# A change to a kernel

A Trainium2 kernel in raw Bass. Each change is traced through the code before it is run; then its result is given, and at the end why.

## The inputs

From the reference program:

~~~python
D_MODEL = 1024
BATCH = 1
SEQ = 512
DEPTH = 1
DEC_BATCH = 8
DEC_SEQ = 4
PAST_LEN = 4096
PAGE_SIZE = 128
D_RNN = D_MODEL
N_LRU_BLOCKS = 16
LRU_BLOCK = D_RNN // N_LRU_BLOCKS
LRU_CONV_W = 4
LRU_C = 8.0
D_CONV = D_MODEL
CONF_CONV_W = 31
N_EXPERTS = 16
N_GROUPS = 4
EXPERTS_PER_GROUP = N_EXPERTS // N_GROUPS
TOP_K = 2
D_EXPERT = D_MODEL // 2
N_IN = 2 * D_RNN + 2 * D_CONV + 2 * D_MODEL
SPLITS = [D_RNN, 2 * D_RNN, 2 * D_RNN + D_CONV, 2 * D_RNN + 2 * D_CONV, 2 * D_RNN + 2 * D_CONV + D_MODEL]
RMS_EPS = 1e-6
LN_EPS = 1e-5
kernel_name = 'hawk_conformer_moe_adaln_step'
~~~

The reference program's inputs, by name, type and shape:

~~~text
x_prompt: float32 [1, 512, 1024]
x_sample: float32 [8, 4, 1024]
state_lru_h: float32 [1, 8, 1024]
state_lru_conv: float32 [1, 8, 3, 1024]
state_conf_conv: float32 [1, 8, 30, 1024]
c_prompt: float32 [1, 1024]
c_sample: float32 [8, 1024]
w_ada: float32 [1, 1024, 6144]
b_ada: float32 [1, 6144]
g_mix: float32 [1, 1024]
g_ffn: float32 [1, 1024]
w_in: float32 [1, 1024, 6144]
b_in: float32 [1, 6144]
lru_conv_w: float32 [1, 4, 1024]
lru_conv_b: float32 [1, 1024]
lru_wa: float32 [1, 16, 64, 64]
lru_ba: float32 [1, 1024]
lru_wx: float32 [1, 16, 64, 64]
lru_bx: float32 [1, 1024]
lru_lambda: float32 [1, 1024]
w_lru_o: float32 [1, 1024, 1024]
conf_conv_w: float32 [1, 31, 1024]
conf_conv_b: float32 [1, 1024]
conf_ln_g: float32 [1, 1024]
conf_ln_b: float32 [1, 1024]
w_conf_o: float32 [1, 1024, 1024]
w_out: float32 [1, 1024, 1024]
w_router: float32 [1024, 16]
b_router: float32 [16]
w_gate: float32 [1, 16, 1024, 512]
w_up: float32 [1, 16, 1024, 512]
w_down: float32 [1, 16, 512, 1024]
g_final: float32 [1024]
~~~

## The kernel

This version passes the check below. Parts that the changes do not touch are left out, as marked.

~~~python
from contextlib import ExitStack
import concourse.bass as bass
from concourse import mybir
F32 = mybir.dt.float32
BF16 = mybir.dt.bfloat16
I32 = mybir.dt.int32
ALU = mybir.AluOpType
ACT = mybir.ActivationFunctionType
AX = mybir.AxisListType.X
P = 128
D = 1024
KC = D // P
TP = 512
NS, TS = 8, 4
TSAMP = NS * TS
T = TP + TSAMP
HALF = T // 2
NSEQ = 1 + NS
TILES = [P, P, P, P, TSAMP]
NT = len(TILES)
GC = 4
GW = GC * P
W3, W30 = 3, 30
NE, NG, EG = 16, 4, 4
DE = D // 2
CAP = P
MORE = (T - 1) // P
MAX_OVER = 2 * T * 4 // (4 * P + 1)
RMS_EPS, LN_EPS = 1e-6, 1e-5
assert MORE == 4
R_LCONV, R_H0, R_CW, R_LW = 0, 24, 32, 63
R_CB, R_LNG, R_LNB, R_BA, R_BX, R_LAM, R_GMIX, R_LB, R_BIN = 67, 68, 69, 70, 71, 72, 73, 74, 75
NVEC = 81
G_U, G_GATE, G_CA, G_CB, G_BL, G_BC = 0, 2, 4, 6, 8, 10
def weight_stream():
    s = [("ada", g) for g in range(4)]
    s += [("in", g) for g in (G_CA, G_CB, G_CA + 1, G_CB + 1, G_U, G_U + 1)]
    s += [("ada", g) for g in range(4, 12)]
    s += [("in", G_GATE), ("in", G_GATE + 1)]
    s += [("in", G_BC), ("co", 0), ("in", G_BC + 1), ("co", 1)]
    s += [("in", G_BL), ("lo", 0), ("in", G_BL + 1), ("lo", 1)]
    s += [("wo", 0), ("wo", 1)]
    return s
def build(nc, a):
    stream = weight_stream()
    NSTREAM = len(stream)
    RING = 3
    assert NSTREAM % RING == 0
    with ExitStack() as ctx:
        def sb(name, shape, dt=F32):
            return ctx.enter_context(nc.sbuf_tensor(name, shape, dt))
        def sem(name):
            return ctx.enter_context(nc.semaphore(name))
        ring_a = sb("ring_a", [P, RING * KC * GW])
        region_c = sb("region_c", [P, 13080])
        region_b = sb("region_b", [P, 12288])
        region_d = sb("region_d", [P, 8704])
        region_e = sb("region_e", [P, 2176])
        def carve(region, at, dims):
            n = 1
            for d in dims:
                n *= d
            v = region[:, at:at + n]
            if len(dims) == 2:
                return v.rearrange("p (a b) -> p a b", a=dims[0])
            if len(dims) == 3:
                return v.rearrange("p (a b c) -> p a b c", a=dims[0], b=dims[1])
            return v
        wslot = [carve(ring_a, s * KC * GW, (KC, GW)) for s in range(RING)]
        xt = carve(region_c, 0, (NT, D))
        mod1 = carve(region_c, 5120, (4 * GW,))
        mod2 = carve(region_c, KC * T, (8 * GW,))
        dc = carve(region_c, 0, (KC, T))
        z = carve(region_c, KC * T, (KC, T))
        u = carve(region_c, 2 * KC * T, (KC, W3 + T))
        merged = carve(region_c, 2 * KC * T, (KC, T))
        hm = carve(region_b, 0, (KC, T))
        glu = carve(region_b, 4352, (KC, W30 + T))
        glu_s = region_b[:, 8944:8944 + KC * NS * (W30 + TS)].rearrange(
            "p (k s t) -> p k s t", k=KC, s=NS)
        sg = carve(region_b, 11120, (2, T))
        ln_mean = carve(region_b, 4352, (T,))
        ln_rstd = carve(region_b, 4352 + T, (T,))
        ln_sq = carve(region_b, 4352 + 2 * T, (2, T))
        x1 = carve(region_b, 4352, (NT, D))
        gt1_bc = carve(region_b, 0, (2, D))
        g2_bc = carve(region_b, 2 * D, (2, D))
        sh2_bc = carve(region_b, 9472, (2, D))
        vec = carve(region_d, 0, (D,))
        sconf = carve(region_d, D, (2, D))
        crow = carve(region_d, 3 * D, (D,))
        xc = carve(region_d, 0, (GC, T))
        tt = carve(region_d, GC * T, (GC, T))
        ii = carve(region_d, 2 * GC * T, (GC, T))
        rec = carve(region_d, 3 * GC * T, (GC, T))
        hf = carve(region_d, 0, (2, D))
        hft = carve(region_d, 2 * D, (2, KC, P))
        xg = carve(region_d, 0, (2, D))
        xgt = carve(region_d, 2 * D, (KC, P))
        act_g = carve(region_d, 3 * D, (DE,))
        act_t = carve(region_d, 3 * D + DE, (DE // P, P))
        yb = carve(region_d, 4 * D, (2, D))
        gt2_bc = carve(region_d, 6 * D, (2, D))
        last_h = carve(region_d, 0, (D,))
        prod = carve(region_e, 0, (TS, NS, 31))
        bg = carve(region_e, 0, (GC, T))
        u_s = region_e[:, 1728:2176].rearrange("p (k s t) -> p k s t", k=KC, s=NS)
        last_glu = carve(region_e, 0, (D,))
        last_u = carve(region_e, D, (D,))
        gffn_bc = carve(region_e, 0, (D,))
        gfin_bc = carve(region_e, D, (D,))
        ya = carve(ring_a, 0, (2, D))
        yc = carve(ring_a, 2 * D, (2, D))
        yo = carve(ring_a, 4 * D, (2, D))
        junk = carve(ring_a, 6 * D, (D,))
        regs = (ring_a, region_c)
        wg = [carve(r, 0, (KC, DE)) for r in regs]
        wu = [carve(r, 4096, (KC, DE)) for r in regs]
        wd = [carve(r, 8192, (DE // P, D)) for r in regs]
        ident = sb("ident", [P, P])
        ones = sb("ones", [P, P])
        tri = sb("tri", [P, P])
        rt = sb("rt", [P, KC, NVEC])
        sct = sb("sct", [P, KC, NSEQ])
        gate_w = [sb("wa_bd", [P, KC, P]), sb("wx_bd", [P, KC, P])]
        hlast = sb("hlast", [P, KC, 1 + TSAMP])
        modt = sb("modt", [P, 2 * KC, NSEQ])
        amod = sb("amod", [P, KC, NSEQ])
        sp4 = sb("sp4", [P, KC])
        spt = sb("spt", [P, 4, KC])
        ssq = sb("ssq", [P, NT])
        rstd = sb("rstd", [P, NT])
        nt1 = sb("nt1", [P, NT])
        eps_ln = sb("eps_ln", [P, 1])
        hst = sb("hst", [P, 2, GC * NS])
        iota_e = sb("iota_e", [P, NE])
        grp_e = sb("grp_e", [P, NE])
        iota_g = sb("iota_g", [P, NG])
        base_e = sb("base_e", [P, NE])
        slot_row = sb("slot_row", [P, P], BF16)
        tokid = sb("tokid", [P, NT, 2], BF16)
        valid = sb("valid", [P, NT])
        wr = sb("wr", [P, KC, NE])
        br = sb("br", [P, NE])
        zero_row = region_e[:, 0:D]
        iota_tmp = region_d[:, 8192:8192 + P].bitcast(I32)
        ps = ctx.enter_context(nc.psum_tensor("ps", [P, 8, 512], F32))
        mod_scr = nc.dram_tensor("mod_scr", (NSEQ, 6 * D), F32, kind="Internal").ap()
        hf_scr = nc.dram_tensor("hf_scr", (T, D), F32, kind="Internal").ap()
        y_scr = nc.dram_tensor("y_scr", ((NE + MAX_OVER) * CAP, D), F32, kind="Internal").ap()
        rb = region_b[:, 2 * D:2 * D + 8 * NT * NE].rearrange("p (j t e) -> p j t e", j=8, t=NT)
        lg, pr, m16, oh1, oh2, key, r6, r7 = (rb[:, j] for j in range(8))
        rank = lg
        rs = sb("rs", [P, 12, NT])
        gsb = region_b[:, 2 * D + 640:2 * D + 740].rearrange("p (j t g) -> p j t g", j=5, t=NT)
        selb = region_b[:, 2 * D + 740:2 * D + 820].rearrange("p (t e) -> p t e", t=NT)
        w12 = sb("w12", [P, 2, NT])
        slot_i = sb("slot_i", [P, 2, NT], I32)
        mb = region_e[:, 0:NT * P].bitcast(BF16).rearrange("p (s t r) -> p s t r", s=2, t=NT)
        idx_f = sb("idx_f", [P, 2, 2])
        idx_i = sb("idx_i", [P, NE], I32)
        cnt = sb("cnt", [P, NE])
        ovf = region_b[:, 3 * D:3 * D + NE * MORE].rearrange("p (e j) -> p e j", j=MORE)
        ovr = region_b[:, 3 * D + 64:3 * D + 64 + 3 * NE * MORE].rearrange("p (a c) -> p a c", a=3)
        ovi = sb("ovi", [P, NE * MORE])
        ovm = region_e[:, 0:2 * MAX_OVER * NE * MORE].rearrange("p (j k c) -> p j k c", j=2, k=MAX_OVER)
        ovk = sb("ovk", [P, MAX_OVER])
        ovt_f = sb("ovt_f", [P, 3, MAX_OVER])
        ovt = sb("ovt", [P, 1 + MAX_OVER], I32)
        ov4 = sb("ov4", [P, NE])
        ovkey = sb("ovkey", [P, NT])
        w_full = [sem(f"w_full{s}") for s in range(RING)]
        ada_ps = sem("ada_ps")
        crow_in = sem("crow_in")
        vec_in = sem("vec_in")
        sconf_in = sem("sconf_in")
        bd_in = sem("bd_in")
        bd_zero = sem("bd_zero")
        x_in = sem("x_in")
        bias_in = sem("bias_in")
        bias2_in = sem("bias2_in")
        ada_act = sem("ada_act")
        ssq_clear = sem("ssq_clear")
        x1_half = sem("x1_half")
        idx_cp = sem("idx_cp")
        ov_key = sem("ov_key")
        slot_ok = sem("slot_ok")
        y_clear = sem("y_clear")
        zero_ok = sem("zero_ok")
        consts = sem("consts")
        pool_step = sem("pool_step")
        dve_step = sem("dve_step")
        act_step = sem("act_step")
        csilu = sem("csilu")
        c_tr = sem("c_tr")
        sct_ok = sem("sct_ok")
        vec_tr = sem("vec_tr")
        rt_ok = sem("rt_ok")
        sconf_tr = sem("sconf_tr")
        sconf_ok = sem("sconf_ok")
        ada_ok = sem("ada_ok")
        modt_tr = sem("modt_tr")
        modt_ok = sem("modt_ok")
        xn_ok = sem("xn_ok")
        ssq_ok = sem("ssq_ok")
        rms_ask = sem("rms_ask")
        rms_sqrt = sem("rms_sqrt")
        rstd_ok = sem("rstd_ok")
        x_tr = sem("x_tr")
        hm_dve = sem("hm_dve")
        hm_act = sem("hm_act")
        pairs = sem("pairs")
        pair_act = sem("pair_act")
        pair_dve = sem("pair_dve")
        conv_new = sem("conv_new")
        prod_ok = sem("prod_ok")
        prod_used = sem("prod_used")
        conv_ok = sem("conv_ok")
        dc_ok = sem("dc_ok")
        us_ok = sem("us_ok")
        xc_ok = sem("xc_ok")
        sp_exp = sem("sp_exp")
        sp_ask = sem("sp_ask")
        sp_ok = sem("sp_ok")
        t_ok = sem("t_ok")
        i_ok = sem("i_ok")
        t_copied = sem("t_copied")
        sqrt_ok = sem("sqrt_ok")
        z_ok = sem("z_ok")
        last_tr = sem("last_tr")
        last_sb = sem("last_sb")
        mean_ok = sem("mean_ok")
        cent_ok = sem("cent_ok")
        sq_ok = sem("sq_ok")
        sq_used = sem("sq_used")
        sd_ok = sem("sd_ok")
        ln_ok = sem("ln_ok")
        sn_ok = sem("sn_ok")
        merged_ok = sem("merged_ok")
        mod_store = sem("mod_store")
        bc_in = sem("bc_in")
        x1_in = sem("x1_in")
        out_ps = sem("out_ps")
        x1_ok = sem("x1_ok")
        hf_dve = sem("hf_dve")
        hf_sum = sem("hf_sum")
        hf_store = [sem(f"hf_store{s}") for s in range(2)]
        hft_tr = sem("hft_tr")
        hft_act = sem("hft_act")
        hft_dve = sem("hft_dve")
        lg_ps = sem("lg_ps")
        lg_ok = sem("lg_ok")
        exp_ask = sem("exp_ask")
        exp_ok = sem("exp_ok")
        sel_ok = sem("sel_ok")
        rank_ps = sem("rank_ps")
        mb_ok = sem("mb_ok")
        idx_ps = sem("idx_ps")
        idx_ok = sem("idx_ok")
        ov_ok = sem("ov_ok")
        wg_full = [sem(f"wg_full{s}") for s in range(2)]
        wu_full = [sem(f"wu_full{s}") for s in range(2)]
        wd_full = [sem(f"wd_full{s}") for s in range(2)]
        xg_full = [sem(f"xg_full{s}") for s in range(2)]
        xgt_ps = sem("xgt_ps")
        xgt_act = sem("xgt_act")
        xgt_dve = sem("xgt_dve")
        gate_ps = sem("gate_ps")
        up_ps = sem("up_ps")
        silu_ok = sem("silu_ok")
        h_ok = sem("h_ok")
        ht_ps = sem("ht_ps")
# ... lines 273 to 291 left out
        def cols(w, g):
            return w[0].rearrange("(k p) n -> p k n", p=P)[:, :, g * GW:(g + 1) * GW]
# ... lines 294 to 300 left out
        def x_rows(t):
            return x_s if t == NT - 1 else x_p[t * P:(t + 1) * P, :]
# ... lines 303 to 316 left out
        def used(eng, n):
            kind, g = stream[n]
            if kind == "ada":
                eng.wait_ge(ada_ps, g + 1)
            elif kind == "wo":
                eng.wait_ge(out_ps, NT * (g + 1))
            else:
                eng.wait_ge(pairs, place[(kind, g, GC - 1)] + 1)
        def pair(n):
            return ps[:, 2 * (n % 2):2 * (n % 2) + 2, 0:HALF]
        def drained(eng, n):
            if n < 0:
                return
            if by_act[n]:
                eng.wait_ge(pair_act, sum(by_act[:n + 1]))
            else:
                eng.wait_ge(pair_dve, n + 1 - sum(by_act[:n + 1]))
        def two(v):
            return v.rearrange("p (h t) -> p h t", h=2)
        def seqs(v):
            return v.rearrange("p (s t) -> p s t", s=NS)
        class Chain:
            def __init__(self, eng, s):
                self.eng, self.s, self.n = eng, s, 0
            def do(self, ins):
                ins.then_inc(self.s, 1)
                self.n += 1
                return ins
            def wait(self):
                self.eng.wait_ge(self.s, self.n)
            def link(self, ins):
                self.do(ins)
                self.wait()
        LAST_DMAS = (1 + NS) + (1 + NS) + 2
        block = ctx.enter_context(nc.Block())
        @block.sync
        def _(sp):
            sp.dma_start(crow[0:1, :], a["c_prompt"]).then_inc(crow_in, 16)
            sp.dma_start(crow[1:NSEQ, :], a["c_sample"]).then_inc(crow_in, 16)
            def load(n):
                if n >= RING:
                    used(sp, n - RING)
                kind, g = stream[n]
                sp.dma_start(wslot[n % RING], source[kind](g)).then_inc(w_full[n % RING], 16)
# ... lines 361 to 405 left out
            def spread(dst, j):
                src = mod_scr[:, j * D:(j + 1) * D]
                sp.dma_start(dst[:, 0, :], src[0:1, :].to_broadcast([P, D])).then_inc(bc_in, 16)
                sp.dma_start(dst[0:TSAMP, 1, :], src[1:NSEQ, :].unsqueeze(1).to_broadcast([NS, TS, D]))\
                  .then_inc(bc_in, 16)
# ... lines 411 to 425 left out
            def load_expert(e, s, used):
                for w, src, full, q in ((wg, a["w_gate"], wg_full, gate_ps), (wu, a["w_up"], wu_full, up_ps),
                                        (wd, a["w_down"], wd_full, y_ps)):
                    if used is not None:
                        sp.wait_ge(q, used)
                    sp.dma_start(w[s], src[0, bass.ds(e, 1)].rearrange("e (k p) n -> p (e k) n", p=P))\
                      .then_inc(full[s], 16)
            used(sp, NSTREAM - 2)
# ... lines 434 to 445 left out
            with sp.If(n_over > 0):
                with sp.Fori(0, n_over) as k:
                    e = sp.value_load(ovt[0:1, bass.ds(k, 1)], min_val=0, max_val=NE - 1)
                    sp.wait_ge(ov_st, k * 16)
                    for w, src in ((wg, a["w_gate"]), (wu, a["w_up"]), (wd, a["w_down"])):
                        sp.dma_start(w[0], src[0, bass.ds(e, 1)].rearrange("e (k p) n -> p (e k) n", p=P))\
                          .then_inc(ov_w, 16)
            with sp.Else():
                sp.nop()
            for t in range(NT):
                sp.wait_ge(fin_ok, t + 1)
                dst = a["yp"][0, t * P:(t + 1) * P, :] if t < NT - 1 else a["ys"].rearrange("s t d -> (s t) d")
                sp.dma_start(dst, yo[0:TILES[t], t % 2, :]).then_inc(y_out[t % 2], 16)
            sp.wait_ge(y_out[0], 16 * 3)
            sp.wait_ge(y_out[1], 16 * 2)
            sp.wait_ge(outs_done, 16)
            sp.wait_ge(last_out, 16 * LAST_DMAS)
        @block.gpsimd
        def _(pool):
            g = nc.gpsimd
            ch = Chain(pool, pool_step)
            ch.do(g.memset(ident[:, :], 0.0))
            ch.do(g.memset(tri[:, :], 0.0))
            ch.wait()
            g.affine_select(out=ident[:, :], in_=ident[:, :], compare_op=ALU.not_equal, fill=1.0,
                            base=0, pattern=[[-1, P]], channel_multiplier=1).then_inc(consts, 1)
            g.affine_select(out=tri[:, :], in_=tri[:, :], compare_op=ALU.is_ge, fill=1.0,
                            base=0, pattern=[[-1, P]], channel_multiplier=1).then_inc(consts, 1)
            g.memset(ones[:, :], 1.0).then_inc(consts, 1)
            for w in gate_w:
                g.memset(w[:, :, :], 0.0).then_inc(bd_zero, 1)
            g.memset(zero_row, 0.0).then_inc(zero_ok, 1)
            def table(dst, pattern, n, cm=0, base=0):
                r = dst.shape[0]
                ch.link(g.iota(iota_tmp[0:r, 0:n], pattern=pattern, base=base, channel_multiplier=cm))
                ch.link(g.tensor_copy(dst, iota_tmp[0:r, 0:n]))
            table(iota_e[:, :], [[1, NE]], NE)
            table(grp_e[:, :], [[1, NG], [0, EG]], NE)
            table(iota_g[:, :], [[1, NG]], NG)
            table(base_e[:, :], [[CAP, NE]], NE)
            table(slot_row[:, :], [[1, P]], P)
            table(tokid[:, :, 0], [[0, NT]], NT, cm=1)
            table(tokid[:, :, 1], [[1, NT]], NT)
            table(ovi[:, :], [[1, NE * MORE]], NE * MORE)
            table(ovk[:, :], [[1, MAX_OVER]], MAX_OVER)
            table(ov4[:, :], [[MORE, NE]], NE)
            ch.link(g.memset(valid[:, :], 0.0))
            ch.link(g.memset(valid[:, 0:NT - 1], 1.0))
            ch.link(g.memset(valid[0:TSAMP, NT - 1:NT], 1.0))
            g.memset(eps_ln[:, :], LN_EPS).then_inc(consts, 1)
            pool.wait_ge(rt_ok, 1)
            for k in range(KC):
                g.tensor_copy(u_s[:, k, :, 0:W3], rt[:, k, R_LCONV:R_LCONV + NS * W3]
                              .rearrange("p (s j) -> p s j", j=W3)).then_inc(us_ok, 1)
            g.memset(u[:, :, 0:W3], 0.0).then_inc(us_ok, 1)
            g.memset(glu[:, :, 0:W30], 0.0).then_inc(conv_new, 1)
            pool.wait_ge(y_clear, 16)
            pool.wait_ge(sconf_ok, 4)
            for k in range(KC):
                pool.wait_ge(conv_ok, k + 1)
                ch.link(g.tensor_copy(glu_s[:, k, :, W30:], seqs(glu[:, k, W30 + TP:])))
                if k:
                    pool.wait_ge(prod_used, k)
                taps = rt[:, k, R_CW:R_CW + 31].unsqueeze(1).to_broadcast([P, NS, 31])
                for s in range(TS):
                    ins = g.tensor_tensor(prod[:, s], glu_s[:, k, :, s:s + 31], taps, ALU.mult)
                ins.then_inc(prod_ok, 1)
            pool.wait_ge(last_sb, 1)
            g.dma_start(a["ccp"][0, 0], last_glu[0:W30, :]).then_inc(last_out, 16)
            for s in range(NS):
                g.dma_start(a["ccs"][0, s, W30 - TS:, :], last_glu[W30 + TS * s:W30 + TS * (s + 1), :])\
                 .then_inc(last_out, 16)
            pool.wait_ge(last_sb, 2)
            g.dma_start(a["lcp"][0, 0], last_u[0:W3, :]).then_inc(last_out, 16)
            for s in range(NS):
                r = W3 + TS * (s + 1)
                g.dma_start(a["lcs"][0, s], last_u[r - W3:r, :]).then_inc(last_out, 16)
            pool.wait_ge(last_sb, 3)
            g.dma_start(a["hp"][0], last_h[0:1, :]).then_inc(last_out, 16)
            g.dma_start(a["hs"][0], last_h[TS:TS * NS + 1:TS, :]).then_inc(last_out, 16)
            for t in range(NT):
                n = TILES[t]
                pool.wait_ge(hf_dve, t + 1)
                if t == 0:
                    pool.wait_ge(bc_in, 16 * 10)
                g.tensor_tensor(hf[0:n, t % 2, :], hf[0:n, t % 2, :], sh2_bc[0:n, t // 4, :], ALU.add)\
                 .then_inc(hf_sum, 1)
                pool.wait_ge(hf_sum, t + 1)
                g.dma_start(hf_scr[t * P:t * P + n, :], hf[0:n, t % 2, :]).then_inc(hf_store[t % 2], 16)
            pool.wait_ge(hf_store[0], 16 * 3)
            pool.wait_ge(hf_store[1], 16 * 2)
            def gather(e, s):
                g.indirect_dma_start(out=xg[:, s, :], out_offset=None, in_=hf_scr,
                                     in_offset=bass.IndirectOffsetOnAxis(ap=idx_i[:, e:e + 1], axis=0))\
                 .then_inc(xg_full[s], 16)
            def store(e, s):
                g.dma_start(y_scr[e * CAP:(e + 1) * CAP, :], yb[0:CAP, s, :]).then_inc(y_store[s], 16)
            pool.wait_ge(lg_ps, NT)
            for e in range(NE + 2):
                if e < NE:
                    if e >= 2:
                        pool.wait_ge(xgt_ps, e - 1)
                    pool.wait_ge(idx_ok, e + 1)
                    gather(e, e % 2)
                if e >= 2:
                    pool.wait_ge(y_act, e - 1)
                    pool.wait_ge(y_dve, e - 1)
                    store(e - 2, e % 2)
            pool.wait_ge(y_store[0], 16 * (NE // 2))
            pool.wait_ge(y_store[1], 16 * (NE // 2))
            pool.wait_ge(ov_ok, 1)
            n_over = pool.value_load(ovt[0:1, MAX_OVER:MAX_OVER + 1], min_val=0, max_val=MAX_OVER)
            tiles_done = pool.alloc_register("tiles_done")
            pool.reg_mov(tiles_done, 0)
            with pool.If(n_over > 0):
                with pool.Fori(0, n_over) as k:
                    pool.wait_ge(ov_idx, k + 1)
                    pool.reg_add(tiles_done, tiles_done, 1)
                    g.indirect_dma_start(out=xg[:, 0, :], out_offset=None, in_=hf_scr,
                                         in_offset=bass.IndirectOffsetOnAxis(ap=idx_i[:, 0:1], axis=0))\
                     .then_inc(ov_x, 16)
                    pool.wait_ge(ov_dve, k * 4 + 4)
                    g.dma_start(y_scr[bass.ds((k + NE) * CAP, CAP), :], yb[0:CAP, 0, :]).then_inc(ov_st, 16)
                    pool.wait_ge(ov_st, k * 16 + 16)
            with pool.Else():
                pool.nop()
            pool.wait_ge(slot_ok, 2)
            for t in range(NT):
                n = TILES[t]
                if t >= 2:
                    pool.wait_ge(fin_dve, t - 1)
                for j, dst in enumerate((ya, yc)):
                    g.indirect_dma_start(out=dst[0:n, t % 2, :], out_offset=None, in_=y_scr,
                                         in_offset=bass.IndirectOffsetOnAxis(ap=slot_i[0:n, j, t:t + 1], axis=0))\
                     .then_inc(y_in[t % 2], 16)
        @block.scalar
        def _(act):
            s_ = nc.scalar
            ch = Chain(act, act_step)
            act.wait_ge(crow_in, 32)
            s_.activation(crow[0:NSEQ, :], crow[0:NSEQ, :], ACT.Silu).then_inc(csilu, 1)
            act.wait_ge(x_in, 16 * NT)
            junk1 = region_d[:, 4 * D:5 * D]
            act.wait_ge(ssq_clear, 1)
            for t in range(NT):
                n = TILES[t]
                s_.activation(junk1[0:n, :], xt[0:n, t, :], ACT.Square, accum_out=ssq[0:n, t:t + 1]).then_inc(ssq_ok, 1)
                act.wait_ge(ssq_ok, t + 1)
            act.wait_ge(sct_ok, 1)
            act.wait_ge(sp_ask, 1)
            s_.activation(spt[:, 1, :], spt[:, 0, :], ACT.Exp, scale=-1.0).then_inc(sp_exp, 1)
            act.wait_ge(rms_ask, 1)
            s_.activation(nt1[:, :], ssq[:, :], ACT.Sqrt).then_inc(rms_sqrt, 1)
            act.wait_ge(rstd_ok, 1)
            for t in range(NT):
                n = TILES[t]
                s_.activation(xt[0:n, t, :], xt[0:n, t, :], ACT.Copy, scale=rstd[0:n, t:t + 1]).then_inc(xn_ok, 1)
            act.wait_ge(modt_ok, 1)
            for t in range(NT - 1):
                act.wait_ge(x_tr, t + 1)
                for k in range(4, KC):
                    ins = s_.activation(hm[:, k, t * P:(t + 1) * P], ps[:, 5 + 2 * (t % 2), (k - 4) * P:(k - 3) * P],
                                        ACT.Identity, bias=modt[:, k, 0:1], scale=amod[:, k, 0:1])
                ins.then_inc(hm_act, 1)
            count = {"sg": 0, "sq": 0}
            def drain(n):
                kind, g, m = work[n]
                act.wait_ge(pairs, n + 1)
                if kind == "in":
                    k = (g % 2) * GC + m
                    bias = rt[:, k, R_BIN + g // 2:R_BIN + g // 2 + 1]
                    if g in (G_CA, G_CA + 1):
                        ins = s_.activation(two(glu[:, k, W30:]), pair(n), ACT.Identity, bias=bias)
                    elif g in (G_CB, G_CB + 1):
                        if k >= 2:
                            act.wait_ge(conv_ok, k - 1)
                        ins = s_.activation(two(sg[:, k % 2, :]), pair(n), ACT.Sigmoid, bias=bias)
                    elif g in (G_U, G_U + 1):
                        ins = s_.activation(two(u[:, k, W3:]), pair(n), ACT.Identity, bias=bias)
                    elif g in (G_GATE, G_GATE + 1):
                        ins = s_.activation(two(z[:, k, :]), pair(n), ACT.Gelu_apprx_tanh, bias=bias)
                    else:
                        if m == 0 and g == G_BL + 1:
                            act.wait_ge(merged_ok, GC)
                        elif m == 0 and g != G_BC:
                            act.wait_ge(pair_dve, GC if g == G_BC + 1 else 2 * GC)
                        elif m == 0:
                            act.wait_ge(last_out, 16 * (2 + 2 * NS))
                        ins = s_.activation(two(bg[:, m, :]), pair(n), ACT.Sigmoid, bias=bias)
                elif kind == "r":
                    k = g * GC + m
                    ins = s_.activation(two(tt[:, m, :]), pair(n), ACT.Sigmoid, bias=rt[:, k, R_BA:R_BA + 1])
                elif kind == "i":
                    k = g * GC + m
                    ins = s_.activation(two(ii[:, m, :]), pair(n), ACT.Sigmoid, bias=rt[:, k, R_BX:R_BX + 1])
                elif kind == "mean":
                    act.wait_ge(last_tr, 1)
                    ins = s_.activation(two(ln_mean), pair(n), ACT.Copy, scale=1.0 / D)
                elif kind == "var":
                    ins = s_.activation(two(ln_rstd), pair(n), ACT.Sqrt, bias=eps_ln[:, :], scale=1.0 / D)
                ins.then_inc(pair_act, 1)
            def squares():
                act.wait_ge(cent_ok, 1)
                for k in range(KC):
                    if k >= 2:
                        act.wait_ge(sq_used, k - 1)
                    s_.activation(ln_sq[:, k % 2, :], dc[:, k, :], ACT.Square).then_inc(sq_ok, 1)
            act.wait_ge(consts, 4)
            for n in range(len(work)):
                if not by_act[n]:
                    continue
                kind, g, m = work[n]
                if (kind, g, m) == ("in", G_GATE, 0):
                    for j in range(4, 12):
                        act.wait_ge(ada_ps, j + 1)
                        s_.activation(mod2[0:NSEQ, (j - 4) * GW:(j - 3) * GW], ps[0:NSEQ, 6 + j % 2, :], ACT.Copy)\
                          .then_inc(ada_act, 1)
                    act.wait_ge(mod_store, 16)
                if (kind, g, m) == ("var", 0, 0):
                    squares()
                if (kind, g, m) == ("in", G_BC, 0):
                    act.wait_ge(ln_ok, 1)
                    for k in range(KC):
                        s_.activation(dc[:, k, :], dc[:, k, :], ACT.Silu, bias=rt[:, k, R_LNB:R_LNB + 1],
                                      scale=rt[:, k, R_LNG:R_LNG + 1]).then_inc(sn_ok, 1)
                drain(n)
                if kind == "i" and m == GC - 1:
                    act.wait_ge(sp_ok, 1)
                    act.wait_ge(pair_act, sum(by_act[:n + 1]))
                    for c in range(GC):
# ... lines 676 to 693 left out
            def xgt_half(e):
                act.wait_ge(xgt_ps, e + 1)
                s_.activation(xgt[:, 4:KC, :], ps[:, 3, :].rearrange("p (k c) -> p k c", k=4), ACT.Copy)\
                  .then_inc(xgt_act, 1)
            def silu(e):
                act.wait_ge(gate_ps, e + 1)
                s_.activation(act_g, ps[:, 0, :], ACT.Silu).then_inc(silu_ok, 1)
            def y_half(e, s, stored=None):
                act.wait_ge(y_ps, e + 1)
                if stored is not None:
                    act.wait_ge(y_store[s], stored)
                s_.activation(yb[:, s, DE:], ps[:, 6, :], ACT.Copy).then_inc(y_act, 1)
            def turn(e):
                act.wait_ge(ht_ps, e + 1)
                s_.activation(act_t, ps[:, 4, :].rearrange("p (k c) -> p k c", k=DE // P), ACT.Copy)\
                  .then_inc(ht_ok, 1)
# ... lines 710 to 805 left out
            def chunk(n, w, m, rhs):
                for k in range(KC):
                    for h in range(2):
                        ins = mm(ps[:, 2 * (n % 2) + h, 0:HALF], w[:, k, m * P:(m + 1) * P],
                                 rhs[:, k, h * HALF:(h + 1) * HALF], start=(k == 0), stop=(k == KC - 1))
                return ins
            def rows_out(src, cols0, n, done):
                for k in range(KC):
                    ins = tr(ps[0:n, 4 + k // 4, (k % 4) * P:(k % 4 + 1) * P], src[:, k, cols0:cols0 + n], ident[:, :])
                ins.then_inc(last_tr, 1)
# ... lines 816 to 904 left out
            def index(e, s):
                pe.wait_ge(mb_ok, e + 1)
                for t in range(NT):
                    ins = mm(ps[:, 6 + s, 256:258], mb[:, s, t, :], tokid[:, t, :], start=(t == 0), stop=(t == NT - 1))
                ins.then_inc(idx_ps, 1)
# ... lines 910 to 912 left out
            def xg_turn(e, s, n16):
                pe.wait_ge(xg_full[s], n16)
                for k in range(KC):
                    ins = tr(ps[:, 2 + k // 4, (k % 4) * P:(k % 4 + 1) * P], xg[:, s, k * P:(k + 1) * P], ident[:, :])
                ins.then_inc(xgt_ps, 1)
            def gate_up(e, s, n16):
                pe.wait_ge(xgt_act, e + 1)
                pe.wait_ge(xgt_dve, e + 1)
                for w, full, b, out_s in ((wg, wg_full, 0, gate_ps), (wu, wu_full, 1, up_ps)):
                    pe.wait_ge(full[s], n16)
                    for k in range(KC):
                        ins = mm(ps[:, b, :], xgt[:, k, :], w[s][:, k, :], start=(k == 0), stop=(k == KC - 1))
                    ins.then_inc(out_s, 1)
            def h_turn(e):
                pe.wait_ge(h_ok, e + 1)
                for k in range(DE // P):
                    ins = tr(ps[:, 4, k * P:(k + 1) * P], act_g[:, k * P:(k + 1) * P], ident[:, :])
                ins.then_inc(ht_ps, 1)
            def down(e, s, n16, before=True):
                pe.wait_ge(ht_ok, e + 1)
                pe.wait_ge(wd_full[s], n16)
                if before:
                    pe.wait_ge(y_act, e)
                    pe.wait_ge(y_dve, e)
                for k in range(DE // P):
                    for h in range(2):
                        ins = mm(ps[:, 5 + h, :], act_t[:, k, :], wd[s][:, k, h * DE:(h + 1) * DE],
                                 start=(k == 0), stop=(k == DE // P - 1))
                ins.then_inc(y_ps, 1)
# ... lines 942 to 997 left out
        def _(dve):
# ... lines 999 to 1008 left out
            ch.link(v.tensor_scalar(spt[:, 0, :], lam, -1.0, None, ALU.mult))
            v.tensor_tensor(spt[:, 0, :], spt[:, 0, :], lam, ALU.max).then_inc(sp_ask, 1)
            v.tensor_copy(spt[:, 3, :], lam).then_inc(rt_ok, 1)
            dve.wait_ge(ssq_ok, NT)
            v.tensor_scalar(ssq[:, :], ssq[:, :], 1.0 / D, RMS_EPS, ALU.mult, ALU.add).then_inc(rms_ask, 1)
            dve.wait_ge(rms_sqrt, 1)
            def newton(n, lo, hi):
                r, q, w = rstd[0:n, lo:hi], nt1[0:n, lo:hi], ssq[0:n, lo:hi]
                ch.link(v.reciprocal(r, q))
                ch.link(v.tensor_tensor(q, r, r, ALU.mult))
                ch.link(v.tensor_tensor(q, q, w, ALU.mult))
                ch.link(v.tensor_scalar(q, q, -0.5, 1.5, ALU.mult, ALU.add))
                return v.tensor_tensor(r, r, q, ALU.mult)
# ... lines 1022 to 1032 left out
            ch.link(v.tensor_tensor(acc, acc, y_, ALU.mult))
            ch.link(v.tensor_scalar(e_, spt[:, 3, :], -1.0, 0.0, ALU.mult, ALU.max))
            ch.link(v.scalar_tensor_tensor(acc, acc, 2.0, e_, ALU.mult, ALU.add))
            v.tensor_scalar(acc, acc, 4.0, None, ALU.mult).then_inc(sp_ok, 1)
            def ada_rows(j, dst):
                dve.wait_ge(ada_ps, j + 1)
                dve.wait_ge(bias_in, 16)
                v.tensor_tensor(dst, ps[0:NSEQ, j % 2, :], dst, ALU.add).then_inc(ada_ok, 1)
# ... lines 1041 to 1120 left out
                def step(x, s):
                    return x[:, :, TP:].rearrange("p m (s t) -> p m s t", s=NS)[:, :, :, s]
# ... lines 1123 to 1132 left out
            def last_rows(i, n, bank_rows):
                dve.wait_ge(last_tr, i + 1)
                dst = (last_glu, last_u, last_h)[i]
                if i == 2:
                    dve.wait_ge(z_ok, 2)
                for h in range(2):
                    ins = v.tensor_copy(dst[0:n, h * 512:(h + 1) * 512], ps[0:n, 4 + h, :])
                ins.then_inc(last_sb, 1)
# ... lines 1141 to 1214 left out
            def hf_turn(t):
                n = TILES[t]
                dve.wait_ge(hft_tr, t + 1)
                v.tensor_copy(hft[:, t % 2, 0:4, 0:n],
                              ps[:, 4, :].rearrange("p (k c) -> p k c", k=4)[:, :, 0:n]).then_inc(hft_dve, 1)
# ... lines 1220 to 1229 left out
            def c16(x):
                return x.unsqueeze(2).to_broadcast([P, NT, NE])
            def row16(x):
                return x[:, :].unsqueeze(1).to_broadcast([P, NT, NE])
            r = [rs[:, j, :] for j in range(12)]
            ch.link(v.tensor_reduce(r[0], lg, AX, ALU.max))
            v.tensor_tensor(lg, lg, c16(r[0]), ALU.subtract).then_inc(exp_ask, 1)
            dve.wait_ge(exp_ok, 1)
# ... lines 1238 to 1241 left out
            h1, l1, h2, l2, gs = (gsb[:, j] for j in range(5))
            ch.do(v.tensor_tensor(h1, quad[:, :, :, 0], quad[:, :, :, 1], ALU.max))
            ch.do(v.tensor_tensor(l1, quad[:, :, :, 0], quad[:, :, :, 1], ALU.min))
            ch.do(v.tensor_tensor(h2, quad[:, :, :, 2], quad[:, :, :, 3], ALU.max))
            ch.link(v.tensor_tensor(l2, quad[:, :, :, 2], quad[:, :, :, 3], ALU.min))
            ch.do(v.tensor_tensor(gs, h1, h2, ALU.max))
            ch.do(v.tensor_tensor(l1, l1, l2, ALU.max))
            ch.link(v.tensor_tensor(h1, h1, h2, ALU.min))
            ch.link(v.tensor_tensor(l1, l1, h1, ALU.max))
            ch.link(v.tensor_tensor(gs, gs, l1, ALU.add))
            ch.link(v.tensor_reduce(r[1], gs, AX, ALU.max))
            ch.link(v.tensor_tensor(h1, gs, r[1].unsqueeze(2).to_broadcast([P, NT, NG]), ALU.is_lt))
            ch.link(v.scalar_tensor_tensor(h1, h1, 100.0, iota_g[:, :].unsqueeze(1).to_broadcast([P, NT, NG]),
# ... lines 1255 to 1259 left out
            for best, idx, oh in ((r[3], r[4], oh1), (r[5], r[6], oh2)):
                ch.link(v.tensor_reduce(best, pr, AX, ALU.max))
                ch.link(v.tensor_tensor(r6, pr, c16(best), ALU.is_lt))
                ch.link(v.scalar_tensor_tensor(r6, r6, 100.0, row16(iota_e), ALU.mult, ALU.add))
# ... lines 1264 to 1270 left out
            ch.do(v.tensor_tensor(w12[:, 0, :], r[3], r[7], ALU.mult))
            ch.do(v.tensor_tensor(w12[:, 1, :], r[5], r[7], ALU.mult))
            dve.wait_ge(rank_ps, 1)
            ch.do(v.tensor_copy(cnt[:, :], ps[:, 7, NT * NE:(NT + 1) * NE]))
            ch.link(v.tensor_copy(rank, ps[:, 7, 0:NT * NE].rearrange("p (t e) -> p t e", t=NT)))
            ch.link(v.tensor_tensor(key, rank, selb[:, :, :], ALU.mult))
            ch.link(v.tensor_scalar(r7, selb[:, :, :], 10000.0, -10000.0, ALU.mult, ALU.add))
            ch.link(v.tensor_tensor(key, key, r7, ALU.add))
            def row_masks(e, s):
                for t in range(NT):
                    ins = v.tensor_scalar(mb[:, s, t, :], slot_row[:, :], key[:, t, bass.ds(e, 1)], None, ALU.is_equal)
                ins.then_inc(mb_ok, 1)
            def row_index(e, s):
                dve.wait_ge(idx_ps, e + 1)
                v.tensor_copy(idx_f[:, s, :], ps[:, 6 + s, 256:258]).then_inc(idx_cp, 1)
                dve.wait_ge(idx_cp, e + 1)
                v.scalar_tensor_tensor(idx_i[:, bass.ds(e, 1)], idx_f[:, s, 1:2], float(P), idx_f[:, s, 0:1],
                                       ALU.mult, ALU.add).then_inc(idx_ok, 1)
            row_masks(0, 0)
            with dve.Fori(0, NE // 2 - 1) as i:
                for s in range(2):
                    row_masks(i * 2 + s + 1, 1 - s)
                    row_index(i * 2 + s, s)
            row_masks(NE - 1, 1)
            row_index(NE - 2, 0)
            row_index(NE - 1, 1)
            def xgt_half(e):
                dve.wait_ge(xgt_ps, e + 1)
                v.tensor_copy(xgt[:, 0:4, :], ps[:, 2, :].rearrange("p (k c) -> p k c", k=4)).then_inc(xgt_dve, 1)
            def hidden(e):
                dve.wait_ge(up_ps, e + 1)
                dve.wait_ge(silu_ok, e + 1)
                v.tensor_tensor(act_g, act_g, ps[:, 1, :], ALU.mult).then_inc(h_ok, 1)
            def y_half(e, s, stored=None):
                dve.wait_ge(y_ps, e + 1)
                if stored is not None:
                    dve.wait_ge(y_store[s], stored)
                v.tensor_copy(yb[:, s, 0:DE], ps[:, 5, :]).then_inc(y_dve, 1)
            xgt_half(0)
            hidden(0)
            xgt_half(1)
            hidden(1)
            y_half(0, 0)
            xgt_half(2)
            hidden(2)
            y_half(1, 1)
            xgt_half(3)
            for j in range(MORE):
                ch.do(v.tensor_scalar(ovf[:, :, j], cnt[:, :], float(CAP * (j + 1)), None, ALU.is_gt))
            ch.wait()
            flags = ovf[:, :, :].rearrange("p e j -> p (e j)")
            ch.link(v.memset(ovr[:, 0, :], 1.0))
            ch.link(v.tensor_tensor_scan(ovr[:, 1, :], ovr[:, 0, :], flags, 0.0, ALU.mult, ALU.add))
            ch.link(v.tensor_copy(ovt[:, MAX_OVER:MAX_OVER + 1], ovr[:, 1, NE * MORE - 1:NE * MORE]))
            ch.link(v.tensor_tensor(ovr[:, 0, :], ovr[:, 1, :], flags, ALU.mult))
            ch.link(v.tensor_scalar(ovr[:, 0, :], ovr[:, 0, :], -1.0, None, ALU.add))
            big, small = [P, MAX_OVER, NE * MORE], [P, MAX_OVER, NE]
            ch.link(v.tensor_tensor(ovm[:, 0], ovr[:, 0, :].unsqueeze(1).to_broadcast(big),
                                    ovk[:, :].unsqueeze(2).to_broadcast(big), ALU.is_equal))
            ch.link(v.tensor_tensor(ovm[:, 1], ovm[:, 0], ovi[:, :].unsqueeze(1).to_broadcast(big), ALU.mult))
            code, first, exp_ = (ovt_f[:, j, :] for j in range(3))
            ch.link(v.tensor_reduce(code, ovm[:, 1], AX, ALU.add))
            ch.link(v.tensor_tensor(ovm[:, 1, :, 0:NE], code.unsqueeze(2).to_broadcast(small),
                                    ov4[:, :].unsqueeze(1).to_broadcast(small), ALU.is_ge))
            ch.link(v.tensor_reduce(exp_, ovm[:, 1, :, 0:NE], AX, ALU.add))
            ch.link(v.tensor_scalar(exp_, exp_, -1.0, None, ALU.add))
            ch.link(v.scalar_tensor_tensor(first, exp_, -float(MORE), code, ALU.mult, ALU.add))
            ch.link(v.tensor_scalar(first, first, float(CAP), float(CAP), ALU.mult, ALU.add))
            v.tensor_copy(ovt[:, 0:MAX_OVER], exp_).then_inc(ov_ok, 1)
            start, step_ = ovr[:, 1, :].rearrange("p (e j) -> p e j", j=MORE), ovr[:, 2, :].rearrange("p (e j) -> p e j", j=MORE)
            ch.link(v.tensor_scalar(ovr[:, 1, :], ovr[:, 1, :], float(CAP), float(CAP * (NE - 1)), ALU.mult, ALU.add))
            for j in range(MORE):
                ch.do(v.tensor_scalar(start[:, :, j], start[:, :, j], -float(CAP * (j + 1)), None, ALU.add))
            ch.wait()
            ch.do(v.tensor_tensor(step_[:, :, 0], start[:, :, 0], base_e[:, :], ALU.subtract))
            for j in range(1, MORE):
                ch.do(v.tensor_tensor(step_[:, :, j], start[:, :, j], start[:, :, j - 1], ALU.subtract))
            ch.link(v.tensor_tensor(r6, rank, row16(base_e), ALU.add))
            for j in range(MORE):
                ch.link(v.tensor_scalar(r7, rank, float(CAP * (j + 1)), None, ALU.is_ge))
                ch.link(v.tensor_tensor(r7, r7, step_[:, :, j].unsqueeze(1).to_broadcast([P, NT, NE]), ALU.mult))
                ch.link(v.tensor_tensor(r6, r6, r7, ALU.add))
            for j, oh in enumerate((oh1, oh2)):
                ch.link(v.tensor_tensor(r7, oh, r6, ALU.mult))
                ch.link(v.tensor_reduce(r[8], r7, AX, ALU.add))
                v.tensor_copy(slot_i[:, j, :], r[8]).then_inc(slot_ok, 1)
                dve.wait_ge(slot_ok, j + 1)
            with dve.Fori(1, NE // 2 - 1) as i:
                for s in range(2):
                    e = i * 2 + 1 + s
                    hidden(e)
                    y_half(e - 1, s, i * 16)
                    xgt_half(e + 1)
            hidden(NE - 1)
            y_half(NE - 2, 0, 16 * (NE // 2 - 1))
            y_half(NE - 1, 1, 16 * (NE // 2 - 1))
            dve.wait_ge(ov_ok, 1)
            n_over = dve.value_load(ovt[0:1, MAX_OVER:MAX_OVER + 1], min_val=0, max_val=MAX_OVER)
            with dve.If(n_over > 0):
                with dve.Fori(0, n_over) as k:
                    e = dve.value_load(ovt[0:1, bass.ds(k, 1)], min_val=0, max_val=NE - 1)
                    v.tensor_scalar(ovkey[:, :], key[:, :, bass.ds(e, 1)].rearrange("p t o -> p (t o)"),
                                    ovt_f[:, 1, bass.ds(k, 1)], None, ALU.subtract).then_inc(ov_key, 1)
                    dve.wait_ge(ov_key, k + 1)
                    for t in range(NT):
                        ins = v.tensor_scalar(mb[:, 0, t, :], slot_row[:, :], ovkey[:, t:t + 1], None, ALU.is_equal)
                    ins.then_inc(mb_ok, 1)
                    dve.wait_ge(ov_pe, k * 5 + 1)
                    v.tensor_copy(idx_f[:, 0, :], ps[:, 7, 0:2]).then_inc(idx_cp, 1)
                    dve.wait_ge(idx_cp, k + NE + 1)
                    v.scalar_tensor_tensor(idx_i[:, 0:1], idx_f[:, 0, 1:2], float(P), idx_f[:, 0, 0:1],
                                           ALU.mult, ALU.add).then_inc(ov_idx, 1)
                    dve.wait_ge(ov_pe, k * 5 + 2)
                    v.tensor_copy(xgt[:, :, :], ps[:, 2:4, :].rearrange("p b (k c) -> p (b k) c", k=4)).then_inc(ov_dve, 1)
                    dve.wait_ge(ov_pe, k * 5 + 3)
                    dve.wait_ge(ov_act, k + 1)
                    v.tensor_tensor(act_g, act_g, ps[:, 1, :], ALU.mult).then_inc(ov_dve, 1)
                    dve.wait_ge(ov_pe, k * 5 + 4)
                    v.tensor_copy(act_t, ps[:, 4, :].rearrange("p (k c) -> p k c", k=DE // P)).then_inc(ov_dve, 1)
                    dve.wait_ge(ov_pe, k * 5 + 5)
                    v.tensor_copy(yb[:, 0, :].rearrange("p (h n) -> p h n", h=2), ps[:, 5:7, :]).then_inc(ov_dve, 1)
            with dve.Else():
                dve.nop()
            def finish(t):
                n = TILES[t]
                dve.wait_ge(fin_act, t + 1)
                v.tensor_scalar(ssq[0:n, t:t + 1], ssq[0:n, t:t + 1], 1.0 / D, RMS_EPS, ALU.mult, ALU.add)\
                 .then_inc(rms_ask, 1)
                dve.wait_ge(rms_sqrt, NT + t + 2)
                ch.link(newton(n, t, t + 1))
                if t >= 2:
                    dve.wait_ge(y_out[t % 2], 16 * (t // 2))
                v.scalar_tensor_tensor(yo[0:n, t % 2, :], x1[0:n, t, :], rstd[0:n, t:t + 1], gfin_bc[0:n, :],
                                       ALU.mult, ALU.mult).then_inc(fin_ok, 1)
            for t in range(NT):
                n = TILES[t]
                y1, y2_, xr = ya[0:n, t % 2, :], yc[0:n, t % 2, :], x1[0:n, t, :]
                dve.wait_ge(y_in[t % 2], 32 * (t // 2 + 1))
                ch.link(v.tensor_scalar(y1, y1, w12[0:n, 0, t:t + 1], None, ALU.mult))
                ch.link(v.scalar_tensor_tensor(y1, y2_, w12[0:n, 1, t:t + 1], y1, ALU.mult, ALU.add))
                ch.link(v.tensor_tensor(y1, y1, gt2_bc[0:n, t // 4, :], ALU.mult))
                v.tensor_tensor(xr, xr, y1, ALU.add).then_inc(fin_dve, 1)
                if t:
                    finish(t - 1)
            finish(NT - 1)
_INS = ['x_prompt', 'x_sample', 'state_lru_h', 'state_lru_conv', 'state_conf_conv', 'c_prompt', 'c_sample',
        'w_ada', 'b_ada', 'g_mix', 'g_ffn', 'w_in', 'b_in', 'lru_conv_w', 'lru_conv_b', 'lru_wa', 'lru_ba',
        'lru_wx', 'lru_bx', 'lru_lambda', 'w_lru_o', 'conf_conv_w', 'conf_conv_b', 'conf_ln_g', 'conf_ln_b',
        'w_conf_o', 'w_out', 'w_router', 'b_router', 'w_gate', 'w_up', 'w_down', 'g_final']
_OUTS = [('yp', (1, 512, 1024)), ('ys', (8, 4, 1024)), ('hp', (1, 1, 1024)), ('lcp', (1, 1, 3, 1024)),
         ('ccp', (1, 1, 30, 1024)), ('hs', (1, 8, 1024)), ('lcs', (1, 8, 3, 1024)), ('ccs', (1, 8, 30, 1024))]
def kernel(**inputs):
    import numpy as _np
    import concourse.bacc as _bacc
    from concourse.bass_utils import run_bass_kernel_spmd as _run
    nc = _bacc.Bacc("TRN2", target_bir_lowering=False, num_devices=1)
    arrays, aps = {}, {}
    for name in _INS:
        x = _np.ascontiguousarray(inputs[name])
        arrays[f"in_{name}"] = x
        aps[name] = nc.dram_tensor(f"in_{name}", x.shape, mybir.dt.from_np(x.dtype), kind="ExternalInput").ap()
    for name, shape in _OUTS:
        aps[name] = nc.dram_tensor(f"out_{name}", shape, F32, kind="ExternalOutput").ap()
    build(nc, aps)
    r = _run(nc, [arrays], core_ids=[0])
    return tuple(r.results[0][f"out_{name}"] for name, _ in _OUTS)
~~~

## The check

Each version is built for the chip and then run in the instruction-level simulator with its race detector on. The run must end, and the outputs must be finite and agree with the reference within bounds. A version can fail by a data race, a semaphore race, a deadlock, NaN or inf, wrong values, a read of memory that it has not written, or a refusal by the build. The simulator fills memory that was never written with NaN and refuses most reads of bytes that still belong to an earlier tile.

## Change 1, to the kernel above

~~~diff
--- before.py
+++ after.py
@@ -159,6 +159,7 @@
         mb = region_e[:, 0:NT * P].bitcast(BF16).rearrange("p (s t r) -> p s t r", s=2, t=NT)
         idx_f = sb("idx_f", [P, 2, 2])
         idx_i = sb("idx_i", [P, NE], I32)
+        idx_ov = sb("idx_ov", [P, 1], I32)
         cnt = sb("cnt", [P, NE])
         ovf = region_b[:, 3 * D:3 * D + NE * MORE].rearrange("p (e j) -> p e j", j=MORE)
         ovr = region_b[:, 3 * D + 64:3 * D + 64 + 3 * NE * MORE].rearrange("p (a c) -> p a c", a=3)
@@ -555,14 +556,13 @@
             pool.wait_ge(y_store[1], 16 * (NE // 2))
             pool.wait_ge(ov_ok, 1)
             n_over = pool.value_load(ovt[0:1, MAX_OVER:MAX_OVER + 1], min_val=0, max_val=MAX_OVER)
-            tiles_done = pool.alloc_register("tiles_done")
-            pool.reg_mov(tiles_done, 0)
             with pool.If(n_over > 0):
                 with pool.Fori(0, n_over) as k:
                     pool.wait_ge(ov_idx, k + 1)
-                    pool.reg_add(tiles_done, tiles_done, 1)
+                    g.tensor_tensor(idx_ov[:, :], idx_i[:, 0:1], idx_i[:, 0:1], ALU.max)
+                    pool.drain()
                     g.indirect_dma_start(out=xg[:, 0, :], out_offset=None, in_=hf_scr,
-                                         in_offset=bass.IndirectOffsetOnAxis(ap=idx_i[:, 0:1], axis=0))\
+                                         in_offset=bass.IndirectOffsetOnAxis(ap=idx_ov[:, :], axis=0))\
                      .then_inc(ov_x, 16)
                     pool.wait_ge(ov_dve, k * 4 + 4)
                     g.dma_start(y_scr[bass.ds((k + NE) * CAP, CAP), :], yb[0:CAP, 0, :]).then_inc(ov_st, 16)
~~~

### Trace

1. Hunks, in order.
   - Hunk 1 adds `idx_ov`, an SBUF tensor [128, 1] of int32, beside `idx_i`.
   - Hunk 2a removes the Pool register `tiles_done`: its allocation, its `reg_mov` and its `reg_add`. No wait goes with them.
   - Hunk 2b adds, inside the overflow loop on Pool, a `tensor_tensor` max from `idx_i[:, 0:1]` into `idx_ov`, then `pool.drain()`.
   - Hunk 2c makes the overflow gather take its offsets from `idx_ov[:, :]`. Semaphore `ov_x` and its increment of 16 stay.

2. Space. The five big tensors take 49152 + 52320 + 49152 + 34816 + 8704 = 194144 bytes per partition. The small printed tensors: `gate_w` 8192, `rt` 2592, `ident`/`ones`/`tri` 1536, `hlast` 1056, `modt` 576, `wr` 512, `sct` and `amod` 576, `hst`, `slot_row` and `ovi` 768, `rs` 240, and the rest 1008, in all 17056. MAX_OVER is 4352 // 513 = 8. The total is 211200 against about 208 KiB, leaving about 1,600. `idx_ov` adds 4 bytes, or 32 if padded. Padding of the odd small tensors is a few hundred bytes at most, so the room holds as far as the printed tensors show.

3. `tiles_done`. Does anything read it? In the printed code it appears only in the three removed lines. The store uses `(k + NE) * CAP` and the waits use `k`. Lines left out lie in other engines' blocks or helpers and this is a Pool local. The `If` body and the `Else` with `pool.nop()` remain nonempty.

4. Legality of the max. Both inputs and the output are SBUF int32 [128, 1], with no PSUM operand, so Pool may touch them. The Trainium skill's GPSIMD page says ordinary elementwise arithmetic goes through fp32, with the exact integer path for add. The row index is `idx_f[:,1] * 128 + idx_f[:,0]`, at most 543 (unmatched rows give 0), far below 2^24. max(x, x) = x, so the value survives conversion. No page lists max on int32 as refused for Pool.

5. Input to the max. On trip k, DVE writes `idx_i[:, 0:1]` with `.then_inc(ov_idx, 1)`; Pool has `pool.wait_ge(ov_idx, k + 1)`. Trip 0 waits 1, trip 3 waits 4, a last trip k = 7 waits 8. Only that DVE line is printed as raising `ov_idx`, so the read follows its writer and the bytes are written on all 128 partitions.

6. Max to gather. Does the gather read `idx_ov` before the max lands? The max has no `then_inc`, and consecutive Pool instructions are not a barrier across the Q7 cores; descriptor generation on cores 0 and 1 would read partitions that the other cores wrote. Between them stands `pool.drain()`. The PSUM page of the Trainium skill says that a drain waits for the engine to go fully idle, unlike a nop, and a Pool write is complete only once it has landed in SBUF. The gather is issued behind it on the same sequencer. The order therefore rests on the drain, which is an explicit barrier.

7. Reuse of `idx_ov`. Trip k = 1 rewrites it; could trip 0's gather still be reading offsets? Pool ends trip 0 with `wait_ge(ov_dve, 4)` and `wait_ge(ov_st, 16)`. The first `ov_dve` increment of trip 0 comes after `dve.wait_ge(ov_pe, 2)`, the transpose of `xg`. The PE overflow body that waits on `ov_x` lies in left-out lines 942 to 997; its structure is untouched. With that wait the gather is finished before `ov_dve` reaches 4. Trip k = 3 waits 16 and 64 the same way.

8. Reuse of `idx_i[:, 0:1]`. DVE rewrites it on trip k + 1. The old reader was the gather; the new one is the max. The max ends before the drain, the drain before the gather's issue, and the gather before `ov_x` and the transpose that DVE waits for at `k*5+2`. The new read ends earlier than the old one did, so the write after it has at least the old ordering.

9. Neighbours. Before the max, Pool's earlier DMAs are the expert stores, already waited on through `y_store`. After it, `slot_i` and `y_scr` are untouched. The drain increments no semaphore, so counts of `ov_x`, `ov_dve` and `ov_st` hold. If `n_over` is 0 the new code is skipped.

10. Weighing. The riskiest access is the gather's read of `idx_ov` just after an unsignalled Pool write; `pool.drain()` closes it. The residual doubts are whether the race check credits a drain and whether int32 max builds on Pool; nothing shown speaks against either. The forecast is a pass.

Verdict before the run: it passes the check (chance of passing: 75 in 100).

### Result

The version was refused by the build.

~~~text
AssertionError: tensor_tensor on nc.gpsimd: max on dt.int32 tiles is rejected by neuron-cc (NCC_EBIR039 "Integer operation max with dtype int32 not supported on Pool engine"): the neuron-cc build used here keeps 32-bit integer compares, max and min on the Vector engine by policy (the compiler back end's canOpExecuteOnPool), not for want of a Pool datapath; use nc.vector.tensor_tensor, and revisit this check if neuron-cc changes that policy
  line 1434, in kernel: build(nc, aps)
  line 464, in build: @block.gpsimd
  line 562, in _: g.tensor_tensor(idx_ov[:, :], idx_i[:, 0:1], idx_i[:, 0:1], ALU.max)
~~~

## Trying a fix

The build stops at line 562 of the version, reached through `build` at line 1434 and the Pool block at line 464. The message names `tensor_tensor` on `nc.gpsimd` with max on int32 tiles, code NCC_EBIR039. `idx_ov` and `idx_i` are both declared I32, so the added line `g.tensor_tensor(idx_ov[:, :], idx_i[:, 0:1], idx_i[:, 0:1], ALU.max)` is exactly that form. It is a policy on compares, max and min, whatever the values are, and nothing has run yet. The max of a value with itself is only a copy. A repair has to move the same 128 indices into `idx_ov` on Pool without such an operation. `tensor_copy` does so and leaves the separate tensor and the drain in place; a move to the Vector engine would discard the Pool step. No other printed Pool line takes an int32 max.

~~~diff
--- before.py
+++ after.py
@@ -560,5 +560,5 @@
                 with pool.Fori(0, n_over) as k:
                     pool.wait_ge(ov_idx, k + 1)
-                    g.tensor_tensor(idx_ov[:, :], idx_i[:, 0:1], idx_i[:, 0:1], ALU.max)
+                    g.tensor_copy(idx_ov[:, :], idx_i[:, 0:1])
                     pool.drain()
                     g.indirect_dma_start(out=xg[:, 0, :], out_offset=None, in_=hf_scr,
~~~

Pool already runs `tensor_copy` from int32 in `table`, and indices of at most 543 survive any fp32 path, so the refusal should go. Space and semaphore counts are unchanged. The hidden risk is the unsignalled copy: its order before the gather and before the next trip's DVE write of `idx_i[:, 0:1]` rests on `pool.drain()`, which waits for the engine to go idle. If the race check does not credit it, a race appears; a pass is likelier. Chance of passing: 77 in 100.

The patched version passed the check.

The run confirms that the build accepts the int32 `tensor_copy` on Pool, that the race check reports nothing, and that the outputs agree; the patched version was not run on a chip. The loop body runs only if `n_over > 0`, and no value of `n_over` is shown, so the pass does not by itself show that the copy, the drain and the gather were exercised. The order before the next trip's write of `idx_i[:, 0:1]` also needs more than the drain: PE must wait for `ov_x` before the transpose that DVE waits for at `k * 5 + 2`, and those PE lines are left out. It cures the fault. The separate `idx_ov`, the Pool step before the gather and the drain all stay, and only the max is given up. No printed line shows another place to mend.

## Why change 1 failed

The deciding rule comes from the build's message: neuron-cc keeps 32-bit integer compares, max and min on the Vector engine, as a policy rather than for lack of a Pool datapath. Before the change the overflow gather read `idx_i[:, 0:1]` directly, behind `pool.wait_ge(ov_idx, k + 1)`, so Pool had no integer max to run in that loop.

On a chip. The build refuses this version, so no program exists and nothing reaches a chip.

The trace in hindsight. Step 4 went wrong. It named the operands correctly as "SBUF int32 [128, 1]", then closed with "No page lists max on int32 as refused for Pool". That was taken as permission. Its support, that the value survives fp32 conversion, concerns the result and not whether the build accepts the opcode and dtype together. The Trainium skill's GPSIMD page grants the exact 32-bit integer path to `TENSOR_TENSOR` add. That path is named for add, so it cannot vouch for max. Step 10 named int32 max on Pool as a doubt and still forecast a pass. Its other doubt, whether the race check credits a drain, met no objection in the patched version, which keeps `pool.drain()`; that settles it only if the overflow loop ran, which the result does not show.

Step 9 is wrong that Pool's earlier DMAs are the expert stores alone: the outputs counted by `last_out`, the stores to `hf_scr` and the expert gathers also come before the max. None of them writes `idx_i` or touches `idx_ov`, so the refusal does not turn on it.

To carry over. When a change adds a Pool `tensor_tensor` on 32-bit integer tiles, check the ALU op with its dtype: this build refuses max on int32, and by the message 32-bit integer compares and min are kept on the Vector engine as well. That integer add runs on Pool is no evidence for them.
